# A change to a kernel

A Trainium2 kernel in raw Bass. Each change is traced through the code before it is run; then its result is given, and at the end why.

## The inputs

From the reference program:

~~~python
D_MODEL = 1024
BATCH = 1
SEQ = 256
DEPTH = 1
D_MIX = D_MODEL
ATT_WIDTH = D_MIX // 2
POOL_WIDTH = D_MIX - ATT_WIDTH
HEAD_DIM = 64
N_HEADS = ATT_WIDTH // HEAD_DIM
IDX_HEADS = 4
IDX_DIM = 64
IDX_ROPE_DIM = 32
INDEX_TOPK = 256
POOL_WINDOWS = (2, 4, 8, 16)
N_POOL_GROUPS = len(POOL_WINDOWS)
POOL_CH = POOL_WIDTH // N_POOL_GROUPS
D_FF = 2816
ROPE_THETA = 10000.0
NORM_EPS = 1e-6
Q_BLOCK = 128
IN_SPLITS = (ATT_WIDTH, ATT_WIDTH, ATT_WIDTH, IDX_HEADS * IDX_DIM, IDX_DIM, IDX_HEADS, POOL_WIDTH)
IN_COLS = sum(IN_SPLITS)
CHUNK = 128
A_WIDTH = D_MODEL
A_HEADS = 8
A_HEAD_DIM = A_WIDTH // A_HEADS
B_WIDTH = D_MODEL
B_GROUPS = 16
B_GROUP_DIM = B_WIDTH // B_GROUPS
CONV_WIDTH = 3
D_FF_2 = ((8 * D_MODEL // 3 + 127) // 128) * 128
N_IN = 2 * A_WIDTH + 3 * B_WIDTH + 2 * D_MODEL
EPS = 1e-6
_drawn_inputs = setup_inputs
def setup_inputs(seed=0):
    out = dict(first_inputs(seed))
    for name, value in second_inputs(seed + 1).items():
        if name != "x":
            out[name + "_2"] = value
    return out
def setup_inputs(seed=0):
    import zlib
    import numpy as np
    out = dict(_drawn_inputs(seed))
    spreads = {}
    factors = {'ffn1_norm': 2.995,
     'q_norm': 8.0,
     'k_norm': 8.0,
     'ffn2_norm': 6.077,
     'sgu_norm_2': 36.528,
     'sgu_b_2': 33.128,
     'ffn2_norm_2': 29.32,
     'pool_scale': 3.932,
     'ffn1_norm_2': 8.0,
     'mix_norm_2': 4.77}
    for name, (base, spread) in spreads.items():
        noise = np.random.default_rng([zlib.crc32(name.encode()), seed]).standard_normal(out[name].shape)
        drawn = base * np.exp(spread * noise) if base else spread * noise
        out[name] = __import__('jax').numpy.asarray(drawn.astype(out[name].dtype))
    for name, factor in factors.items():
        out[name] = (out[name] * factor).astype(out[name].dtype)
    return out
~~~

## The kernel

This version passes the check below. Parts that the changes do not touch are left out, as marked.

~~~python
from contextlib import ExitStack
import numpy as np
import concourse.bass as bass
from concourse import mybir
F32 = mybir.dt.float32
F32R = mybir.dt.float32r
BF16 = mybir.dt.bfloat16
ALU = mybir.AluOpType
ACT = mybir.ActivationFunctionType
AX = mybir.AxisListType
P = 128
D = 1024
S = 256
KC = D // P
TT = S // P
FF = 2816
FC = FF // P
HEADS, HD = 8, 64
ATT = HEADS * HD
PAIRS = ATT // P
IH, ID, IROT = 4, 64, 32
TOPK = 64
POOLS = (2, 4, 8, 16)
THETA = 10000.0
EPS = 1e-6
SGU_HEADS = 8
CONV = 3
BW = 1024
HALF = BW // 2
RING = 4
IDX_W = IH * ID + ID + IH
IDX_K = BW // IDX_W
IDX_B = -(-KC // IDX_K)
TOK_K = BW // 512
TOK_B = KC // TOK_K
FFN_B = 3 * FC
UP_B = 2 * FC
LEAD = 6
LOOPED = FC - LEAD
MIX1_B = 4 * TOK_B + IDX_B + KC
CONV_B, GATE_B = 3 * KC, 4 * KC
MIX2_B = 2 * TOK_B + CONV_B + KC + GATE_B + KC
START = np.cumsum([0, FFN_B, MIX1_B, FFN_B, FFN_B, MIX2_B, FFN_B]).tolist()
BLOCKS = START[-1]
X_NEW = np.cumsum([0, KC, 4, KC, KC, 4, KC]).tolist()
COLS = {"ffn1": 0, "mix": 8, "ffn2": 16, "ffn1_2": 24, "mix_2": 32, "ffn2_2": 40, "final": 48, "sgu": 56,
        "conv": 64, "pool": 88}
NCOLS = 92
PHASE_GAIN = ["ffn1", "mix", "ffn2", "ffn1_2", "mix_2", "ffn2_2", "final"]
C_COS, C_SIN, C_ICOS, C_ISIN, C_ID, C_BAND = 0, 128, 256, 288, 320, 448
NCONST = 448 + 2 * 4 * 256
UNSEL, NEG, MASKED = -3.0e38, -2.0e38, -1.0e30
def build(nc, stream, x_in, cols_in, rows_in, const_in, sgu_w_in, pool_w_in, out):
    ctx = ExitStack()
    with ctx:
        def sb(name, shape, dt=F32):
            return ctx.enter_context(nc.sbuf_tensor(name, shape, dt))
        def sem(name):
            return ctx.enter_context(nc.semaphore(name))
        w_raw = sb("w_raw", [P, RING, BW])
        w_hi = sb("w_hi", [P, RING, BW], F32R)
        w_lo = sb("w_lo", [P, RING, BW], F32R)
# ... lines 63 to 134 left out
        pair = [ctx.enter_context(nc.psum_tensor(f"pair{i}", [P, 2, 512], F32)) for i in range(4)]
        bank = [pair[i // 2][:, i % 2, :] for i in range(8)]
        ident = const[:, C_ID:C_ID + P]
        def acc(m):
            return bank[m // 2][:, (m % 2) * S:(m % 2 + 1) * S]
        arrived = [sem(f"arrived{i}") for i in range(RING)]
        half_arrived = [sem(f"half_arrived{i}") for i in range(2)]
        half_hi_done = sem("half_hi_done")
        half_split = sem("half_split")
        w_hi_done = sem("w_hi_done")
        w_split = sem("w_split")
        w_used = sem("w_used")
        x_loaded = [sem(f"x_loaded{c}") for c in range(4)]
        cols_loaded = sem("cols_loaded")
        const_loaded = sem("const_loaded")
        rows_loaded = sem("rows_loaded")
        sgu_loaded = sem("sgu_loaded")
        pool_loaded = sem("pool_loaded")
        spare_set = sem("spare_set")
# ... lines 154 to 249 left out
        diagonal_done = sem("diagonal_done")
        spread_done = sem("spread_done")
        stored = sem("stored")
        block = ctx.enter_context(nc.Block())
        @block.sync
        def _(sp):
            for n in range(2):
                sp.dma_start(w_raw[:, n, 0:HALF], stream[n, :, 0:HALF]).then_inc(half_arrived[n], 16)
            for n in range(2):
                sp.dma_start(w_raw[:, n, HALF:BW], stream[n, :, HALF:BW]).then_inc(arrived[n], 16)
            for c in range(2, 4):
                sp.dma_start(x[:, 2 * c:2 * c + 2, :], x_in[:, 2 * c:2 * c + 2, :]).then_inc(x_loaded[c], 16)
            for n in range(2, RING):
                sp.dma_start(w_raw[:, n, :], stream[n]).then_inc(arrived[n], 16)
            with sp.Fori(1, BLOCKS // RING) as i:
                for j in range(RING):
                    sp.wait_ge(w_split, RING * i + (j - RING + 1))
                    sp.dma_start(w_raw[:, j, :],
                                 stream[bass.ds(RING * i + j, 1), :, :].rearrange("a p c -> p (a c)")
                                 ).then_inc(arrived[j], 16)
            for n in range(BLOCKS // RING * RING, BLOCKS):
                sp.wait_ge(w_split, n - RING + 1)
                sp.dma_start(w_raw[:, n % RING, :], stream[n]).then_inc(arrived[n % RING], 16)
            for c in range(4):
                sp.wait_ge(out_ready, c + 1)
                sp.dma_start(out[:, 2 * c:2 * c + 2, :], x_sq[:, 2 * c:2 * c + 2, :]).then_inc(stored, 16)
            sp.wait_ge(stored, 64)
        @block.gpsimd
        def _(pool):
# ... lines 279 to 281 left out
            def add_squares(p):
                for k in range(1, KC):
                    pool.wait_ge(x_sq_done, KC * p + k + 1)
                    if k > 1:
                        pool.wait_ge(x_sq_added, (KC - 1) * p + k - 1)
                    nc.gpsimd.tensor_tensor(x_sq[:, 0, :], x_sq[:, 0, :], x_sq[:, k, :], ALU.add).then_inc(x_sq_added, 1)
            def hidden_lo(e):
                for f in range(FC):
                    pool.wait_ge(hid_hi_done, FC * e + f + 1)
                    nc.gpsimd.tensor_tensor(hid_lo[:, f, :], hid_b[:, f % 2, :], hid_hi[:, f, :].bitcast(F32),
                                            ALU.subtract).then_inc(hid_split, 1)
            add_squares(0)
            pool.dma_start(const[:], const_in).then_inc(const_loaded, 16)
# ... lines 295 to 315 left out
            def terms_together(a):
                pool.wait_ge(qk_sin, 4 * (a + 1))
                pool.wait_ge(qk_cos, 2 * (a + 1))
                for t in range(TT):
                    nc.gpsimd.tensor_tensor(qk_b[:, 2 * a + t, :], qk_b[:, 2 * a + t, :], qk_a[:, 2 * a + t, :],
                                            ALU.add).then_inc(qk_roped, 1)
# ... lines 322 to 328 left out
            def conv_lo(m):
                pool.wait_ge(yb_hi_done, m + 1)
                nc.gpsimd.tensor_tensor(yb_lo[:, m, :], conv_y, yb_hi[:, m, :].bitcast(F32), ALU.subtract).then_inc(yb_split, 1)
            def scale_gate_b(m):
                pool.wait_ge(gb_added, m + 1)
                nc.gpsimd.tensor_tensor(gb_s, gb_s, rstd[:], ALU.mult).then_inc(gb_scaled, 1)
# ... lines 335 to 347 left out
            for m in range(KC):
                pool.wait_ge(mix_hi_done, 4 + HEADS + m + 1)
                nc.gpsimd.tensor_tensor(mix_lo[:, m, :], merged, mix_hi[:, m, :].bitcast(F32), ALU.subtract).then_inc(mix_split, 1)
            add_squares(5)
            hidden_lo(3)
        @block.scalar
        def _(act):
            def split(n, i=0, per=0):
                if n >= BLOCKS:
                    return
                slot = n % RING
                act.wait_ge(arrived[slot], 16 * (n // RING + 1) + 16 * (per // RING) * i)
                if n >= RING:
                    act.wait_ge(w_used, n - RING + 1 + per * i)
                nc.scalar.activation(w_hi[:, slot, :], w_raw[:, slot, :], ACT.Copy).then_inc(w_hi_done, 1)
            def square(p, k):
                nc.scalar.activation(x_sq[:, k, :], x[:, k, :], ACT.Square).then_inc(x_sq_done, 1)
            def input_hi(p, k):
                g = COLS[PHASE_GAIN[p]] + k
                nc.scalar.activation(x_hi[:, k, :], x[:, k, :], ACT.Identity, scale=cols[:, g:g + 1]).then_inc(x_hi_done, 1)
            def gained(k):
                g = COLS["final"] + k
                nc.scalar.activation(x[:, k, :], x[:, k, :], ACT.Identity, scale=cols[:, g:g + 1]).then_inc(x_gained, 1)
            def first_input():
                for c in range(4):
                    act.wait_ge(x_loaded[c], 16)
                    input_hi(0, 2 * c)
                    input_hi(0, 2 * c + 1)
                    if c == 1:
                        for n in range(2):
                            act.wait_ge(arrived[n], 16)
                            nc.scalar.activation(w_hi[:, n, HALF:BW], w_raw[:, n, HALF:BW], ACT.Copy).then_inc(w_hi_done, 1)
                    if 1 <= c < 3:
                        square(0, 2 * c - 2)
                        square(0, 2 * c - 1)
                split(2)
                for k in range(4, KC):
                    square(0, k)
            def paired_input(p):
                for c in range(4):
                    act.wait_ge(x_new, X_NEW[p - 1] + c + 1)
                    input_hi(p, 2 * c)
                    input_hi(p, 2 * c + 1)
                    if 1 <= c < 3:
                        square(p, 2 * c - 2)
                        square(p, 2 * c - 1)
                split(START[p] + 2)
                for k in range(4, KC):
                    square(p, k)
            def rms_root(p):
                act.wait_ge(ms_done, p + 1)
                nc.scalar.activation(root[:], ms[:], ACT.Sqrt).then_inc(root_done, 1)
            def ffn(e, n0, p):
                for b in range(3, 8):
                    split(n0 + b)
                rms_root(p)
                def fetch(f, j, i=0):
                    act.wait_ge(w_used, n0 + 2 * f + 2 + 8 * i)
                    nc.scalar.activation(low_s[:], pair[j][:, :, S:2 * S], ACT.Copy).then_inc(low_copied, 1)
                def gate(f):
                    act.wait_ge(gate_scaled, FC * e + 1 + f)
                    nc.scalar.activation(silu, gate_s, ACT.Silu).then_inc(silu_done, 1)
                def hidden(f, i=0):
                    act.wait_ge(hid_done, FC * e + 1 + f + 4 * i)
                    nc.scalar.activation(hid_hi[:, bass.ds(4 * i + f, 1), :], hid_b[:, f % 2, :].unsqueeze(1),
                                         ACT.Copy).then_inc(hid_hi_done, 1)
                def step(f, i=0):
                    fetch(f - 2, f % 4, i)
                    hidden(f - 3, i)
                    split(n0 + 2 * f + 2, i, 8)
                    gate(4 * i + (f - 2))
                    split(n0 + 2 * f + 3, i, 8)
                fetch(0, 2)
                split(n0 + 8)
                gate(0)
                fetch(1, 3)
                hidden(0)
                split(n0 + 9)
                gate(1)
                for f in range(4, LEAD):
                    step(f)
                with act.Fori(0, LOOPED // 4) as i:
                    for j in range(4):
                        step(LEAD + j, i)
                fetch(FC - 2, FC % 4)
                hidden(FC - 3)
                split(n0 + UP_B + 2)
                gate(FC - 2)
                fetch(FC - 1, (FC + 1) % 4)
                hidden(FC - 2)
                gate(FC - 1)
                split(n0 + UP_B + 3)
                hidden(FC - 1)
                def output(m):
                    act.wait_ge(x_new, X_NEW[p] + m + 1)
                    if p < 5:
                        input_hi(p + 1, m)
                    square(p + 1, m)
                    if p == 5:
                        act.wait_ge(x_sq_done, KC * 6 + m + 1)
                        gained(m)
                if p == 5:
                    act.wait_ge(spare_set, 1)
                    nc.scalar.activation(spare[:], zeros[:, 0:1], ACT.Sqrt).then_inc(spare_set, 1)
                for b in range(1, FC):
                    split(n0 + UP_B + b + 3)
                    for m in range(KC - 1):
                        if DOWN_LAST[m] == b - 1:
                            output(m)
                output(KC - 1)
            def attention_mixer(n0, p):
# ... lines 459 to 463 left out
                def tokens_out(dst, src, used, done):
                    act.wait_ge(w_used, n0 + used)
                    for t in range(TT):
                        nc.scalar.activation(dst[t], src[t], ACT.Identity, scale=r_col[:, t:t + 1]).then_inc(done, 1)
                def token_squares(a):
                    act.wait_ge(qk_cos, 2 * a + 2)
                    act.wait_ge(qk_sin, 4 * a + 4)
                    for t in range(TT):
                        nc.scalar.activation(q_tok[:, 2 * a + t, :], bank[4 + 2 * a + t][:, :], ACT.Square,
                                             scale=r_col[:, t:t + 1]).then_inc(qk_sq, 1)
# ... lines 474 to 492 left out
                act.wait_ge(idx_T, 1)
                nc.scalar.activation(qiT[:].rearrange("p c s -> p (c s)"), bank[6][:, :], ACT.Copy).then_inc(idx_T_copied, 1)
                nc.scalar.activation(kiT[:], bank[7][:, 0:S], ACT.Copy).then_inc(idx_T_copied, 1)
                split(n0 + 16)
                split(n0 + 17)
# ... lines 498 to 507 left out
                for g in range(4):
                    act.wait_ge(pool_mean, g // 2 + 1)
                    nc.scalar.activation(pool_in[:, g, :], bank[2 + g // 2][:, (g % 2) * S:(g % 2 + 1) * S],
                                         ACT.Copy).then_inc(pool_mean_copied, 1)
                split(n0 + 20)
                for g in range(4):
# ... lines 514 to 521 left out
                for b in range(4):
                    act.wait_ge(qk_T, b + 1)
                    nc.scalar.activation((qT, kT)[b // 2][:, 2 * (b % 2):2 * (b % 2) + 2, :],
                                         bank[(6, 7, 4, 5)[b]][:].rearrange("p (c s) -> p c s", c=2),
                                         ACT.Copy).then_inc(qk_T_copied, 1)
                for s in range(1, HEADS + 4):
                    if s >= 4:
# ... lines 529 to 531 left out
                        nc.scalar.activation(mix_hi[lo:lo + HD, hd // 2, :], bank[7][lo:lo + HD, 0:S],
                                             ACT.Copy).then_inc(mix_hi_done, 1)
                    if 3 <= s <= HEADS + 2:
                        hd = s - 3
# ... lines 536 to 538 left out
                        nc.scalar.activation(probT[:, hd % 2, :], bank[6][:, 0:3 * P],
                                             ACT.Copy).then_inc(probT_copied, 1)
                    if s <= HEADS:
                        hd = s - 1
# ... lines 543 to 552 left out
            def gated_mixer(n0, p):
# ... lines 554 to 570 left out
                def high_gate_b(m):
                    act.wait_ge(w_used, n0 + 8 + 3 * m + 3)
                    nc.scalar.activation(gb_low, bank[4 * (m % 2) + 2][:, S:2 * S], ACT.Copy).then_inc(gb_copied, 1)
                def first_tap(m):
                    act.wait_ge(conv_read, m + 1)
                    nc.scalar.activation(conv_a, conv_in[:, 0:S], ACT.Identity,
                                         scale=cols[:, COLS["conv"] + m:COLS["conv"] + m + 1]).then_inc(tap_done, 1)
                def conv_hi(m):
                    act.wait_ge(conv_done, m + 1)
                    nc.scalar.activation(yb_hi[:, m, :], conv_y, ACT.Copy).then_inc(yb_hi_done, 1)
                for m in range(KC):
                    b = n0 + 8 + 3 * m
# ... lines 583 to 587 left out
                    act.wait_ge(w_used, b + 2)
                    nc.scalar.activation(low_s[:], pair[2 * (m % 2)][:, :, S:2 * S], ACT.Copy).then_inc(cx_copied, 1)
                    if m:
                        conv_hi(m - 1)
# ... lines 592 to 600 left out
                def u_act(m):
                    act.wait_ge(u_scaled, m + 1)
                    nc.scalar.activation(u_s[:, m, :], u_s[:, m, :], ACT.Gelu_apprx_tanh).then_inc(u_gelu, 1)
                def ya_part(m):
                    act.wait_ge(ya_done, m + 1)
                    nc.scalar.activation(ya_hi[:, m, :], u_s[:, m, :], ACT.Copy).then_inc(ya_hi_done, 1)
                for m in range(3):
                    u_act(m)
# ... lines 609 to 626 left out
                for m in range(KC):
# ... lines 628 to 630 left out
                    act.wait_ge(w_used, b + 2)
                    nc.scalar.activation(low_s[:], pair[j][:, :, S:2 * S], ACT.Copy).then_inc(gates_copied, 1)
                    split(b + 5)
                    act.wait_ge(gates_scaled, m + 1)
                    nc.scalar.activation(sig, gates, ACT.Sigmoid).then_inc(sig_done, 1)
                    split(b + 6)
                    act.wait_ge(w_used, b + 4)
                    nc.scalar.activation(hid_b[:], pair[j + 1][:, :, S:2 * S], ACT.Copy).then_inc(y_copied, 1)
                    split(b + 7)
                    act.wait_ge(merged_done, m + 1)
                    nc.scalar.activation(mix_hi[:, m, :], merged, ACT.Copy).then_inc(mix_hi_done, 1)
                for b in range(76, 82):
                    split(n0 + b)
            act.dma_start(x[:, 0:2, :], x_in[:, 0:2, :]).then_inc(x_loaded[0], 16)
            act.dma_start(cols[:], cols_in).then_inc(cols_loaded, 16)
            act.dma_start(x[:, 2:4, :], x_in[:, 2:4, :]).then_inc(x_loaded[1], 16)
            act.wait_ge(filled, 1)
            nc.scalar.activation(spare[:], zeros[:, 0:1], ACT.Copy).then_inc(spare_set, 1)
            for n in range(2):
                act.wait_ge(half_arrived[n], 16)
                nc.scalar.activation(w_hi[:, n, 0:HALF], w_raw[:, n, 0:HALF], ACT.Copy).then_inc(half_hi_done, 1)
            act.wait_ge(cols_loaded, 16)
            first_input()
            ffn(0, START[0], 0)
            attention_mixer(START[1], 1)
            paired_input(2)
            ffn(1, START[2], 2)
            ffn(2, START[3], 3)
# ... lines 659 to 664 left out
        def _(dve):
            steps = [0]
            def step(ins):
                steps[0] += 1
                ins.then_inc(dve_step, 1)
                dve.wait_ge(dve_step, steps[0])
            def split(n, i=0, per=0):
                if n >= BLOCKS:
                    return
                slot = n % RING
                dve.wait_ge(w_hi_done, n + 1 + per * i)
                nc.vector.tensor_tensor(w_lo[:, slot, :], w_raw[:, slot, :], w_hi[:, slot, :].bitcast(F32),
                                        ALU.subtract).then_inc(w_split, 1)
            def input_lo(p, k):
                g = COLS[PHASE_GAIN[p]]
                dve.wait_ge(x_hi_done, 8 * p + k + 1)
                nc.vector.scalar_tensor_tensor(x_lo[:, k, :], x[:, k, :], cols[:, g + k:g + k + 1],
                                               x_hi[:, k, :].bitcast(F32), ALU.mult, ALU.subtract).then_inc(x_split, 1)
            def residual(p):
                for c in range(4):
                    if c < 3:
                        dve.wait_ge(acc_done, 3 * (p // 3) + c + 1)
                    else:
                        dve.wait_ge(w_used, START[p + 1])
                    two = x[:, 2 * c:2 * c + 2, :].rearrange("p a s -> p (a s)")
                    nc.vector.tensor_tensor(two, bank[c][:, :], two, ALU.add).then_inc(x_new, 1)
                    if c:
                        input_lo(p + 1, 2 * c - 2)
                        input_lo(p + 1, 2 * c - 1)
                input_lo(p + 1, KC - 2)
                input_lo(p + 1, KC - 1)
                split(START[p + 1] + 2)
            def inv_root(ms_ap, root_ap, nt, r):
                step(nc.vector.reciprocal(r, root_ap))
                step(nc.vector.scalar_tensor_tensor(nt, ms_ap, -0.5, r, ALU.mult, ALU.mult))
                step(nc.vector.tensor_tensor(nt, nt, r, ALU.mult))
                return nc.vector.scalar_tensor_tensor(r, nt, 1.5, r, ALU.add, ALU.mult)
            def mean_square(p):
                dve.wait_ge(sumsq_done, p + 1)
                nc.vector.tensor_scalar(ms[:], bank[STAT[p]][:, 0:S], 1.0 / D, EPS, ALU.mult, ALU.add).then_inc(ms_done, 1)
            def inverse_root(p):
                dve.wait_ge(root_done, p + 1)
                inv_root(ms[:], root[:], newton[:], rstd[:]).then_inc(rstd_done, 1)
                dve.wait_ge(rstd_done, p + 1)
            def rms(p):
                mean_square(p)
                inverse_root(p)
            def token_scales(n):
                dve.wait_ge(rT_done, n)
                for t in range(TT):
                    last = nc.vector.tensor_copy(r_col[:, t:t + 1], bank[2][:, t * P:t * P + 1])
                    step(last)
                nc.vector.tensor_scalar(r_col16[:], r_col[:], IH ** -0.5 * ID ** -0.5, None,
                                        ALU.mult).then_inc(r_col_done, 1)
            def ffn(e, n0, p):
                for b in range(3, 7):
                    split(n0 + b)
                mean_square(p)
                split(n0 + 7)
                inverse_root(p)
                def add(f, j, reused=True):
                    if reused:
                        dve.wait_ge(hid_done, FC * e + f)
                    dve.wait_ge(low_copied, FC * e + 1 + f)
                    nc.vector.tensor_tensor(sum_s, pair[j][:, :, 0:S], low_s[:], ALU.add).then_inc(parts_added, 1)
                    dve.wait_ge(parts_added, FC * e + 1 + f)
                    nc.vector.tensor_tensor(gate_s, gate_s, rstd[:], ALU.mult).then_inc(gate_scaled, 1)
                def product(f, slot, reused=True):
                    dve.wait_ge(silu_done, FC * e + 1 + f)
                    if reused:
                        dve.wait_ge(hid_split, FC * e + f - 1)
                    nc.vector.tensor_tensor(hid_b[:, slot, :], silu, up_s, ALU.mult).then_inc(hid_done, 1)
                def step(f, i=0):
                    add(4 * i + (f - 2), f % 4)
                    split(n0 + 2 * f + 2, i, 8)
                    product(4 * i + (f - 2), f % 2)
                    split(n0 + 2 * f + 3, i, 8)
                add(0, 2, e > 0)
                split(n0 + 8)
                product(0, 0, e > 0)
                add(1, 3)
                split(n0 + 9)
                product(1, 1, e > 0)
                for f in range(4, LEAD):
                    step(f)
                with dve.Fori(0, LOOPED // 4) as i:
                    for j in range(4):
                        step(LEAD + j, i)
# ... lines 753 to 758 left out
                def output(m):
                    if DOWN_ENDS[m]:
                        dve.wait_ge(w_used, n0 + UP_B + DOWN_LAST[m] + 1)
                    else:
                        dve.wait_ge(down_done, (KC - 2) * e + m + 1 - sum(DOWN_ENDS[:m]))
                    y_s = y_b[:, m % 2, :]
                    nc.vector.tensor_reduce(y_s, bank[m % 4].rearrange("p (a s) -> p s a", a=2), AX.X,
                                            ALU.add).then_inc(down_read, 1)
                    dve.wait_ge(down_read, KC * e + m + 1)
                    nc.vector.scalar_tensor_tensor(y_s, y_s, 0.5, rstd[:], ALU.mult, ALU.mult).then_inc(y_scaled, 1)
                    dve.wait_ge(y_scaled, KC * e + m + 1)
                    nc.vector.tensor_tensor(x[:, m, :], x[:, m, :], y_s, ALU.add).then_inc(x_new, 1)
# ... lines 771 to 780 left out
            def attention_mixer(n0, p):
# ... lines 782 to 786 left out
                def heads_of(tile):
                    return tile.rearrange("p (h d) -> p h d", d=HD)
                def rotation_terms(a):
                    dve.wait_ge(w_used, n0 + 4 * a + 4)
                    h = HD // 2
                    for t in range(TT):
                        src, dst = heads_of(bank[4 + 2 * a + t]), heads_of(qk_b[:, 2 * a + t, :])
                        nc.vector.tensor_tensor(heads_of(qk_a[:, 2 * a + t, :]), src,
                                                rope_c[:, a, t, :].unsqueeze(1).to_broadcast([P, HEADS, HD]),
                                                ALU.mult).then_inc(qk_cos, 1)
                        for lo, hi in ((0, h), (h, 0)):
                            nc.vector.tensor_tensor(dst[:, :, lo:lo + h], src[:, :, hi:hi + h],
                                                    rope_s[:, a, t, lo:lo + h].unsqueeze(1).to_broadcast([P, HEADS, h]),
                                                    ALU.mult).then_inc(qk_sin, 1)
                def token_square_sums(a):
                    dve.wait_ge(qk_sq, 2 * a + 2)
                    step(nc.vector.tensor_reduce(qk_ss[:, 16 * a:16 * a + 16],
                                                 q_tok[:, 2 * a:2 * a + 2, :].rearrange("p t (h d) -> p (t h) d", d=HD),
                                                 AX.X, ALU.add))
# ... lines 806 to 828 left out
                step(nc.vector.tensor_tensor(t4, x1, sin, ALU.mult))
                nc.vector.tensor_tensor(x1, t1, t2, ALU.subtract).then_inc(idx_roped, 1)
                nc.vector.tensor_tensor(x2, t3, t4, ALU.add).then_inc(idx_roped, 1)
                split(n0 + 13)
# ... lines 833 to 848 left out
                for hd in range(IH):
                    for t in range(TT):
# ... lines 851 to 855 left out
                        else:
                            dve.wait_ge(score_sum, TT * hd + t - 1)
                            last = nc.vector.scalar_tensor_tensor(dst, rel[t][:, hd, :], w, dst, ALU.mult, ALU.add)
                        last.then_inc(score_done if hd == IH - 1 else score_sum, 1)
                split(n0 + 17)
                def top_round(r):
                    for t in range(TT):
                        if r:
                            dve.wait_ge(top_taken, TT * (r - 1) + t + 1)
                        else:
                            dve.wait_ge(score_done, t + 1)
                        nc.vector.max(top8[:, t, :], score[:, t, 0:(t + 1) * P]).then_inc(top_found, 1)
                    for t in range(TT):
                        dve.wait_ge(top_found, TT * r + t + 1)
                        nc.vector.match_replace(score[:, t, 0:(t + 1) * P], top8[:, t, :], score[:, t, 0:(t + 1) * P],
                                                UNSEL).then_inc(top_taken, 1)
# ... lines 872 to 877 left out
                for g in range(4):
                    dve.wait_ge(mix_hi_done, 2 * (g // 2) + 2)
                    nc.vector.scalar_tensor_tensor(mix_lo[:, PAIRS + g, :],
                                                   bank[2 + g // 2][:, (g % 2) * S:(g % 2 + 1) * S],
                                                   cols[:, COLS["pool"] + g:COLS["pool"] + g + 1],
                                                   mix_hi[:, PAIRS + g, :].bitcast(F32), ALU.mult,
                                                   ALU.subtract).then_inc(mix_split, 1)
                top_round(4)
                top_round(5)
# ... lines 887 to 901 left out
                for s in range(1, HEADS + 4):
# ... lines 903 to 911 left out
                    if s >= 4:
# ... lines 913 to 915 left out
                        nc.vector.tensor_tensor(mix_lo[lo:lo + HD, hd // 2, :], bank[7][lo:lo + HD, 0:S],
                                                mix_hi[lo:lo + HD, hd // 2, :].bitcast(F32),
                                                ALU.subtract).then_inc(mix_split, 1)
                    if 2 <= s <= HEADS + 1:
                        hd = s - 2
# ... lines 921 to 929 left out
            def gated_mixer(n0, p):
# ... lines 931 to 940 left out
                def tap(m, k):
                    g = COLS["conv"] + k * KC + m
                    return cols[:, g:g + 1]
                def conv_input(m):
                    dve.wait_ge(gc_scaled, m + 1)
                    nc.vector.tensor_tensor(conv_in[:, 1:S + 1], xb_s, gc_s, ALU.mult).then_inc(conv_read, 1)
                def other_taps(m):
                    dve.wait_ge(tap_done, m + 1)
                    for k in (1, 2):
                        if k == 2:
                            dve.wait_ge(conv_mid, 2 * m + 1)
                        nc.vector.scalar_tensor_tensor(conv_a, conv_in[:, k:S + k], tap(m, k), conv_a, ALU.mult,
                                                       ALU.add).then_inc(conv_mid, 1)
                def add_gate_b(m):
                    dve.wait_ge(gb_copied, m + 1)
                    nc.vector.tensor_tensor(gb_s, bank[4 * (m % 2) + 2][:, 0:S], gb_low, ALU.add).then_inc(gb_added, 1)
                def conv_output(m):
                    dve.wait_ge(gb_scaled, m + 1)
                    dve.wait_ge(conv_mid, 2 * m + 2)
                    if m:
                        dve.wait_ge(yb_split, m)
                    nc.vector.tensor_tensor(conv_y, conv_a, gb_s, ALU.mult).then_inc(conv_done, 1)
# ... lines 963 to 993 left out
                def u_scale(m):
                    dve.wait_ge(w_used, n0 + 32 + m + 1)
                    nc.vector.tensor_tensor(u_s[:, m, :], bank[4 + (m + 3) % 4][:, 0:S], rstd[:], ALU.mult).then_inc(u_scaled, 1)
                def ya_part(m):
                    dve.wait_ge(ya_hi_done, m + 1)
                    nc.vector.tensor_tensor(ya_lo[:, m, :], u_s[:, m, :], ya_hi[:, m, :].bitcast(F32),
                                            ALU.subtract).then_inc(ya_split, 1)
                u_scale(0)
                split(n0 + 36)
# ... lines 1003 to 1053 left out
                        dve.wait_ge(mix_split, 4 + HEADS + m)
                    nc.vector.tensor_tensor(merged, branch[:, 0:S], branch[:, S:2 * S], ALU.add).then_inc(merged_done, 1)
                    split(b + 7)
                for b in range(76, 82):
                    split(n0 + b)
                residual(p)
            for n in range(2):
                dve.wait_ge(half_hi_done, n + 1)
                nc.vector.tensor_tensor(w_lo[:, n, 0:HALF], w_raw[:, n, 0:HALF], w_hi[:, n, 0:HALF].bitcast(F32),
                                        ALU.subtract).then_inc(half_split, 1)
            for k in range(4):
                input_lo(0, k)
            for n in range(2):
                dve.wait_ge(w_hi_done, n + 1)
                nc.vector.tensor_tensor(w_lo[:, n, HALF:BW], w_raw[:, n, HALF:BW], w_hi[:, n, HALF:BW].bitcast(F32),
                                        ALU.subtract).then_inc(w_split, 1)
            for k in range(4, KC):
                input_lo(0, k)
            split(2)
            ffn(0, START[0], 0)
# ... lines 1074 to 1092 left out
        def _(pe):
            def three(dst, a_hi, a_lo, b_hi, b_lo, first, last):
                nc.tensor.matmul(dst, a_hi, b_hi, start=first, stop=False, skip_group_check=True)
                nc.tensor.matmul(dst, a_hi, b_lo, start=False, stop=False, skip_group_check=True)
                return nc.tensor.matmul(dst, a_lo, b_hi, start=False, stop=last, skip_group_check=True)
            def both(dst, a_hi, a_lo, b_hl, first, last):
                nc.tensor.matmul(dst, a_hi, b_hl.rearrange("p a s -> p (a s)"), start=first, stop=False, skip_group_check=True)
                return nc.tensor.matmul(dst[:, 0:S], a_lo, b_hl[:, 0, :], start=False, stop=last, skip_group_check=True)
            def wide_block(n, dst, b_hl, i=0, per=0):
                slot = n % RING
                pe.wait_ge(w_split, n + 1 + per * i)
                for k in range(KC):
                    w = slice(k * P, (k + 1) * P)
                    last = both(dst[:], w_hi[:, slot, w], w_lo[:, slot, w], b_hl[:, k, :, :], k == 0, k == KC - 1)
                last.then_inc(w_used, 1)
            def feature_block(n, dst, b_hi, b_lo, i=0, per=0, p=None, ready=None):
                slot = n % RING
                pe.wait_ge(w_split, n + 1 + per * i)
                for k in range(KC):
                    if p is not None:
                        pe.wait_ge(x_split, 8 * p + k + 1)
                    if ready is not None:
                        pe.wait_ge(ready, k + 1)
                    w = slice(k * P, (k + 1) * P)
                    last = three(dst, w_hi[:, slot, w], w_lo[:, slot, w], b_hi[:, k, :], b_lo[:, k, :], k == 0, k == KC - 1)
                last.then_inc(w_used, 1)
            def token_block(n, b, per_block, width, dst, p=None):
                slot = n % RING
                pe.wait_ge(w_split, n + 1)
                for kk in range(min(per_block, KC - b * per_block)):
                    k = b * per_block + kk
                    if p is not None:
                        pe.wait_ge(x_split, 8 * p + k + 1)
                    for t in range(TT):
                        tok, w = slice(t * P, (t + 1) * P), slice(kk * width, (kk + 1) * width)
                        last = three(dst[t][:, 0:width], x_hi[:, k, tok], x_lo[:, k, tok], w_hi[:, slot, w],
                                     w_lo[:, slot, w], k == 0, k == KC - 1)
                last.then_inc(w_used, 1)
            def chunk_block(n, b_hi, b_lo, i=0, per=0, first=False, part=range(KC)):
                slot = n % RING
                pe.wait_ge(w_split, n + 1 + per * i)
                for m in part:
                    w = slice(m * P, (m + 1) * P)
                    last = three(acc(m), w_hi[:, slot, w], w_lo[:, slot, w], b_hi, b_lo, first and m % 2 == 0, False)
                    if m == KC - 1:
                        last.then_inc(w_used, 1)
            def last_chunk(n, b_hi, b_lo):
                slot = n % RING
                pe.wait_ge(w_split, n + 1)
                for m in range(KC):
                    w = slice(m * P, (m + 1) * P)
                    last = three(acc(m), w_hi[:, slot, w], w_lo[:, slot, w], b_hi, b_lo, False, True)
                    if m % 2 and m < KC - 1:
                        last.then_inc(acc_done, 1)
                last.then_inc(w_used, 1)
            def sum_squares(p):
                pe.wait_ge(x_sq_added, (KC - 1) * (p + 1))
                nc.tensor.matmul(bank[STAT[p]][:, 0:S], ones[:], x_sq[:, 0, :], start=True, stop=True,
                                 skip_group_check=True).then_inc(sumsq_done, 1)
            def token_scales(p):
                pe.wait_ge(rstd_done, p + 1)
                for t in range(TT):
                    last = nc.tensor.transpose(bank[2][:, t * P:(t + 1) * P], rstd[:, t * P:(t + 1) * P], ident)
                last.then_inc(rT_done, 1)
            def ffn(e, n0, p):
                if p == 0:
                    pe.wait_ge(half_split, 2)
                for k in range(KC):
                    if k == (KC // 2 if p == 0 else 0):
                        pe.wait_ge(w_split, n0 + 2)
                    pe.wait_ge(x_split, 8 * p + k + 1)
                    w = slice(k * P, (k + 1) * P)
                    for c in range(2):
                        slot = (n0 + c) % RING
                        last = both(bank[4 + c][:, :], w_hi[:, slot, w], w_lo[:, slot, w], x_hl[:, k, :, :], k == 0, k == KC - 1)
                        if k == KC - 1:
                            last.then_inc(w_used, 1)
                wide_block(n0 + 2, bank[6], x_hl)
                wide_block(n0 + 3, bank[7], x_hl)
                sum_squares(p)
                def chunk(f, j, i=0):
                    wide_block(n0 + 2 * f, bank[2 * j], x_hl, i, 8)
                    wide_block(n0 + 2 * f + 1, bank[2 * j + 1], x_hl, i, 8)
                for f in range(2, LEAD):
                    if f == 3:
                        pe.wait_ge(ms_done, p + 1)
                    elif f >= 4:
                        pe.wait_ge(parts_added, FC * e + f - 3)
                    chunk(f, (f + 2) % 4)
                with pe.Fori(0, LOOPED // 4) as i:
                    for j in range(4):
                        pe.wait_ge(parts_added, 4 * i + (FC * e + LEAD + j - 3))
                        chunk(LEAD + j, j, i)
                for m in range(KC):
                    if m == 0:
                        pe.wait_ge(parts_added, FC * e + FC - 3)
                    elif m == 2:
                        pe.wait_ge(parts_added, FC * e + FC - 2)
                    elif m >= 4:
                        pe.wait_ge(down_read, KC * e + m - 3)
                    for k in range(FC):
                        tile = FC * m + k
                        n, w = n0 + UP_B + tile // KC, slice(tile % KC * P, (tile % KC + 1) * P)
                        if tile % KC == 0:
                            pe.wait_ge(w_split, n + 1)
                        if m == 0:
                            pe.wait_ge(hid_split, FC * e + k + 1)
                        last = both(bank[m % 4][:, :], w_hi[:, n % RING, w], w_lo[:, n % RING, w], hid_hl[:, k, :, :], k == 0,
                                    k == FC - 1)
                        if tile % KC == KC - 1:
                            last.then_inc(w_used, 1)
                        elif k == FC - 1:
                            last.then_inc(down_done, 1)
            def attention_mixer(n0, p):
# ... lines 1207 to 1258 left out
                pe.wait_ge(rel_done, 4)
                def pooled(g, part=range(KC)):
                    chunk_block(n0 + 19 + g, mix_hi[:, PAIRS + g, :], mix_lo[:, PAIRS + g, :], first=(g == 0), part=part)
                pooled(0)
# ... lines 1263 to 1378 left out
            for k in range(KC):
                pe.wait_ge(x_sq_done, KC * 6 + k + 1)
                for t in range(TT):
                    last = nc.tensor.matmul(bank[4][:, t:t + 1], x_sq[:, k, t * P:(t + 1) * P], ones[:, 0:1],
                                            start=(k == 0 and t == 0), stop=(k == KC - 1), skip_group_check=True)
            last.then_inc(sumsq_done, 1)
            for t in range(TT):
                pe.wait_ge(diagonal_done, t + 1)
                last = nc.tensor.matmul(bank[5][:, t * P:(t + 1) * P], ones[:], newton[:, t * P:(t + 1) * P],
                                        start=True, stop=True, skip_group_check=True)
            last.then_inc(spread_done, 1)
MIX1_SPLITS = (1, 2, 4, 7, 9)
DOWN_LAST = [((m + 1) * FC - 1) // KC for m in range(KC)]
DOWN_ENDS = [((m + 1) * FC) % KC == 0 for m in range(KC)]
STAT = [3, 3, 3, 3, 3, 3, 4]
WARM = 16
def _cols(a):
    return np.asarray(a, np.float32).reshape(-1, P).T
def _features(w):
    return w.reshape(KC, P, -1, P).transpose(2, 1, 0, 3).reshape(-1, P, BW)
def _tokens(w, per_block):
    width = w.shape[1]
    n = -(-KC // per_block)
    out = np.zeros((n, P, BW), np.float32)
    for k in range(KC):
        b, j = divmod(k, per_block)
        out[b, :, j * width:(j + 1) * width] = w[k * P:(k + 1) * P]
    return out
def _chunks(w):
    return w.reshape(-1, P, BW)
def _ffn(gate, up, down):
    g, u = _features(gate), _features(up)
    d = down.reshape(FC, P, KC, P).transpose(2, 0, 1, 3).reshape(FC, KC, P, P).transpose(0, 2, 1, 3).reshape(FC, P, BW)
    return np.concatenate([np.stack([w[f] for f in range(FC) for w in (g, u)]), d])
# ... lines 1413 to 1415 left out
    def tables(half):
        inv = np.float32(THETA) ** (-np.arange(half, dtype=np.float32) / np.float32(half))
        ang = pos[:, None] * inv[None, :]
        return np.cos(ang), np.sin(ang)
# ... lines 1420 to 1434 left out
def kernel(**inputs):
# ... lines 1436 to 1445 left out
    stream = np.concatenate([
        _ffn(w1["ffn1_w_gate"], w1["ffn1_w_up"], w1["ffn1_w_down"]),
        _tokens(wi[:, 0:ATT], TOK_K), _tokens(wi[:, ATT:2 * ATT], TOK_K), _tokens(wi[:, 3 * ATT:n_idx], IDX_K),
        _tokens(wi[:, n_idx:], TOK_K), _tokens(wi[:, 2 * ATT:3 * ATT], TOK_K), wo[4:], wo[:4],
        _ffn(w1["ffn2_w_gate"], w1["ffn2_w_up"], w1["ffn2_w_down"]),
        _ffn(up1[:, :FF], up1[:, FF:], w1["ffn1_w_out_2"]),
# ... lines 1452 to 1472 left out
    args = [nc.dram_tensor(k, v.shape, F32, kind="ExternalInput").ap() for k, v in arrays.items()]
    args.append(nc.dram_tensor("out", (P, KC, S), F32, kind="ExternalOutput").ap())
# ... lines 1475 to 1479 left out
~~~

## The check

Each version is built for the chip and then run in the instruction-level simulator with its race detector on. The run must end, and the outputs must be finite and agree with the reference within bounds. A version can fail by a data race, a semaphore race, a deadlock, NaN or inf, wrong values, a read of memory that it has not written, or a refusal by the build. The simulator fills memory that was never written with NaN and refuses most reads of bytes that still belong to an earlier tile.

## Change 1, to the kernel above

~~~diff
--- before.py
+++ after.py
@@ -26,7 +26,7 @@
 SGU_HEADS = 8
 CONV = 3
 BW = 1024
-HALF = BW // 2
+HALF, QUARTER = BW // 2, BW // 4
 RING = 4
 IDX_W = IH * ID + ID + IH
 IDX_K = BW // IDX_W
@@ -138,13 +138,14 @@
         def acc(m):
             return bank[m // 2][:, (m % 2) * S:(m % 2 + 1) * S]
         arrived = [sem(f"arrived{i}") for i in range(RING)]
-        half_arrived = [sem(f"half_arrived{i}") for i in range(2)]
-        half_hi_done = sem("half_hi_done")
-        half_split = sem("half_split")
+        quarter_arrived = [sem(f"quarter_arrived{i}") for i in range(2)]
+        quarter_hi_done = sem("quarter_hi_done")
+        quarter_split = sem("quarter_split")
         w_hi_done = sem("w_hi_done")
         w_split = sem("w_split")
         w_used = sem("w_used")
-        x_loaded = [sem(f"x_loaded{c}") for c in range(4)]
+        x_first = [sem(f"x_first{k}") for k in range(2)]
+        x_loaded = [sem(f"x_loaded{c}") for c in range(1, 4)]
         cols_loaded = sem("cols_loaded")
         const_loaded = sem("const_loaded")
         rows_loaded = sem("rows_loaded")
@@ -253,12 +254,13 @@
         block = ctx.enter_context(nc.Block())
         @block.sync
         def _(sp):
-            for n in range(2):
-                sp.dma_start(w_raw[:, n, 0:HALF], stream[n, :, 0:HALF]).then_inc(half_arrived[n], 16)
+            for q in range(2):
+                for n in range(2):
+                    part = slice(q * QUARTER, (q + 1) * QUARTER)
+                    sp.dma_start(w_raw[:, n, part], stream[n, :, part]).then_inc(quarter_arrived[n], 16)
             for n in range(2):
                 sp.dma_start(w_raw[:, n, HALF:BW], stream[n, :, HALF:BW]).then_inc(arrived[n], 16)
-            for c in range(2, 4):
-                sp.dma_start(x[:, 2 * c:2 * c + 2, :], x_in[:, 2 * c:2 * c + 2, :]).then_inc(x_loaded[c], 16)
+            sp.dma_start(x[:, 6:8, :], x_in[:, 6:8, :]).then_inc(x_loaded[2], 16)
             for n in range(2, RING):
                 sp.dma_start(w_raw[:, n, :], stream[n]).then_inc(arrived[n], 16)
             with sp.Fori(1, BLOCKS // RING) as i:
@@ -368,19 +370,32 @@
             def gained(k):
                 g = COLS["final"] + k
                 nc.scalar.activation(x[:, k, :], x[:, k, :], ACT.Identity, scale=cols[:, g:g + 1]).then_inc(x_gained, 1)
+            def first_quarter(q):
+                for n in range(2):
+                    part = slice(q * QUARTER, (q + 1) * QUARTER)
+                    act.wait_ge(quarter_arrived[n], 16 * (q + 1))
+                    nc.scalar.activation(w_hi[:, n, part], w_raw[:, n, part], ACT.Copy).then_inc(quarter_hi_done, 1)
             def first_input():
-                for c in range(4):
-                    act.wait_ge(x_loaded[c], 16)
-                    input_hi(0, 2 * c)
-                    input_hi(0, 2 * c + 1)
-                    if c == 1:
-                        for n in range(2):
-                            act.wait_ge(arrived[n], 16)
-                            nc.scalar.activation(w_hi[:, n, HALF:BW], w_raw[:, n, HALF:BW], ACT.Copy).then_inc(w_hi_done, 1)
-                    if 1 <= c < 3:
-                        square(0, 2 * c - 2)
-                        square(0, 2 * c - 1)
+                first_quarter(0)
+                act.wait_ge(cols_loaded, 16)
+                for k in range(2):
+                    act.wait_ge(x_first[k], 16)
+                    input_hi(0, k)
+                first_quarter(1)
+                act.wait_ge(x_loaded[0], 16)
+                for k in range(2, 4):
+                    input_hi(0, k)
+                for n in range(2):
+                    act.wait_ge(arrived[n], 16)
+                    nc.scalar.activation(w_hi[:, n, HALF:BW], w_raw[:, n, HALF:BW], ACT.Copy).then_inc(w_hi_done, 1)
+                for c in range(2, 4):
+                    act.wait_ge(x_loaded[c - 1], 16)
+                    for k in range(2 * c, 2 * c + 2):
+                        input_hi(0, k)
                 split(2)
+                for k in range(4):
+                    square(0, k)
+                split(3)
                 for k in range(4, KC):
                     square(0, k)
             def paired_input(p):
@@ -398,7 +413,7 @@
                 act.wait_ge(ms_done, p + 1)
                 nc.scalar.activation(root[:], ms[:], ACT.Sqrt).then_inc(root_done, 1)
             def ffn(e, n0, p):
-                for b in range(3, 8):
+                for b in range(3 if p else 4, 8 if p else 10):
                     split(n0 + b)
                 rms_root(p)
                 def fetch(f, j, i=0):
@@ -418,11 +433,13 @@
                     gate(4 * i + (f - 2))
                     split(n0 + 2 * f + 3, i, 8)
                 fetch(0, 2)
-                split(n0 + 8)
+                if p:
+                    split(n0 + 8)
                 gate(0)
                 fetch(1, 3)
                 hidden(0)
-                split(n0 + 9)
+                if p:
+                    split(n0 + 9)
                 gate(1)
                 for f in range(4, LEAD):
                     step(f)
@@ -641,15 +658,13 @@
                     nc.scalar.activation(mix_hi[:, m, :], merged, ACT.Copy).then_inc(mix_hi_done, 1)
                 for b in range(76, 82):
                     split(n0 + b)
-            act.dma_start(x[:, 0:2, :], x_in[:, 0:2, :]).then_inc(x_loaded[0], 16)
+            act.dma_start(x[:, 0, :], x_in[:, 0, :]).then_inc(x_first[0], 16)
             act.dma_start(cols[:], cols_in).then_inc(cols_loaded, 16)
-            act.dma_start(x[:, 2:4, :], x_in[:, 2:4, :]).then_inc(x_loaded[1], 16)
+            act.dma_start(x[:, 1, :], x_in[:, 1, :]).then_inc(x_first[1], 16)
+            act.dma_start(x[:, 2:4, :], x_in[:, 2:4, :]).then_inc(x_loaded[0], 16)
+            act.dma_start(x[:, 4:6, :], x_in[:, 4:6, :]).then_inc(x_loaded[1], 16)
             act.wait_ge(filled, 1)
             nc.scalar.activation(spare[:], zeros[:, 0:1], ACT.Copy).then_inc(spare_set, 1)
-            for n in range(2):
-                act.wait_ge(half_arrived[n], 16)
-                nc.scalar.activation(w_hi[:, n, 0:HALF], w_raw[:, n, 0:HALF], ACT.Copy).then_inc(half_hi_done, 1)
-            act.wait_ge(cols_loaded, 16)
             first_input()
             ffn(0, START[0], 0)
             attention_mixer(START[1], 1)
@@ -717,10 +732,10 @@
                 nc.vector.tensor_scalar(r_col16[:], r_col[:], IH ** -0.5 * ID ** -0.5, None,
                                         ALU.mult).then_inc(r_col_done, 1)
             def ffn(e, n0, p):
-                for b in range(3, 7):
+                for b in range(3, 7 if p else 9):
                     split(n0 + b)
                 mean_square(p)
-                split(n0 + 7)
+                split(n0 + (7 if p else 9))
                 inverse_root(p)
                 def add(f, j, reused=True):
                     if reused:
@@ -740,10 +755,12 @@
                     product(4 * i + (f - 2), f % 2)
                     split(n0 + 2 * f + 3, i, 8)
                 add(0, 2, e > 0)
-                split(n0 + 8)
+                if p:
+                    split(n0 + 8)
                 product(0, 0, e > 0)
                 add(1, 3)
-                split(n0 + 9)
+                if p:
+                    split(n0 + 9)
                 product(1, 1, e > 0)
                 for f in range(4, LEAD):
                     step(f)
@@ -1057,12 +1074,14 @@
                 for b in range(76, 82):
                     split(n0 + b)
                 residual(p)
-            for n in range(2):
-                dve.wait_ge(half_hi_done, n + 1)
-                nc.vector.tensor_tensor(w_lo[:, n, 0:HALF], w_raw[:, n, 0:HALF], w_hi[:, n, 0:HALF].bitcast(F32),
-                                        ALU.subtract).then_inc(half_split, 1)
-            for k in range(4):
-                input_lo(0, k)
+            for q in range(2):
+                for n in range(2):
+                    part = slice(q * QUARTER, (q + 1) * QUARTER)
+                    dve.wait_ge(quarter_hi_done, 2 * q + n + 1)
+                    nc.vector.tensor_tensor(w_lo[:, n, part], w_raw[:, n, part], w_hi[:, n, part].bitcast(F32),
+                                            ALU.subtract).then_inc(quarter_split, 1)
+                for k in range(2 * q, 2 * q + 2):
+                    input_lo(0, k)
             for n in range(2):
                 dve.wait_ge(w_hi_done, n + 1)
                 nc.vector.tensor_tensor(w_lo[:, n, HALF:BW], w_raw[:, n, HALF:BW], w_hi[:, n, HALF:BW].bitcast(F32),
@@ -1155,9 +1174,9 @@
                     last = nc.tensor.transpose(bank[2][:, t * P:(t + 1) * P], rstd[:, t * P:(t + 1) * P], ident)
                 last.then_inc(rT_done, 1)
             def ffn(e, n0, p):
-                if p == 0:
-                    pe.wait_ge(half_split, 2)
                 for k in range(KC):
+                    if p == 0 and k in (0, 2):
+                        pe.wait_ge(quarter_split, k + 2)
                     if k == (KC // 2 if p == 0 else 0):
                         pe.wait_ge(w_split, n0 + 2)
                     pe.wait_ge(x_split, 8 * p + k + 1)
@@ -1169,7 +1188,8 @@
                             last.then_inc(w_used, 1)
                 wide_block(n0 + 2, bank[6], x_hl)
                 wide_block(n0 + 3, bank[7], x_hl)
-                sum_squares(p)
+                if p:
+                    sum_squares(p)
                 def chunk(f, j, i=0):
                     wide_block(n0 + 2 * f, bank[2 * j], x_hl, i, 8)
                     wide_block(n0 + 2 * f + 1, bank[2 * j + 1], x_hl, i, 8)
@@ -1179,6 +1199,8 @@
                     elif f >= 4:
                         pe.wait_ge(parts_added, FC * e + f - 3)
                     chunk(f, (f + 2) % 4)
+                    if p == 0 and f == 2:
+                        sum_squares(p)
                 with pe.Fori(0, LOOPED // 4) as i:
                     for j in range(4):
                         pe.wait_ge(parts_added, 4 * i + (FC * e + LEAD + j - 3))
@@ -1391,7 +1413,7 @@
 DOWN_LAST = [((m + 1) * FC - 1) // KC for m in range(KC)]
 DOWN_ENDS = [((m + 1) * FC) % KC == 0 for m in range(KC)]
 STAT = [3, 3, 3, 3, 3, 3, 4]
-WARM = 16
+WARM = 12
 def _cols(a):
     return np.asarray(a, np.float32).reshape(-1, P).T
 def _features(w):
~~~

### Trace

1. Hunks in order.
   - Constants: adds `QUARTER` = 256.
   - Semaphores: `half_*` becomes `quarter_arrived[2]`, `quarter_hi_done` and `quarter_split`. `x_first[2]` is new, and `x_loaded` has three entries.
   - SP: four quarter loads of `w_raw` slots 0 and 1. The x load is now chunk 6:8 only.
   - ACT `first_input`: `first_quarter`, reordered `input_hi`, squares moved after `split(2)`, and `split(3)` moved in.
   - ACT `ffn`: phase 0 splits 4..9 before `rms_root`; splits 8 and 9 leave their later places.
   - ACT start: x goes out as 0, 1, 2:4, 4:6; the half splits and the `cols_loaded` wait leave.
   - DVE `ffn`: splits 3..8, `mean_square`, then split 9.
   - DVE start: quarter subtracts with `input_lo` between them.
   - PE `ffn`: waits on `quarter_split`; `sum_squares(0)` moves after chunk 2.
   - `WARM` goes from 16 to 12.

2. Quarter bytes. q=0 covers columns 0..255, which is k = 0,1; q=1 covers 256..511, which is k = 2,3. The DVE issues subtracts in the order (q0,n0), (q0,n1), (q1,n0), (q1,n1), each incrementing `quarter_split`. PE has `pe.wait_ge(quarter_split, k + 2)`: 2 at k=0 and 4 at k=2. At k=4 it waits for `w_split` 2, the second halves. Every `w_lo` column has its producer awaited, and `w_hi` is covered through the chain from ACT.

3. ACT to DVE count. ACT increments `quarter_hi_done` in the order (0,0), (0,1), (1,0), (1,1). DVE waits `2 * q + n + 1` = 1, 2, 3, 4. A single engine increments it in queue order, so the count names the right piece.

4. x and gains. `x_first[0]`, `x_first[1]`, `x_loaded[0]` (2:4), `x_loaded[1]` (4:6) and `x_loaded[2]` (6:8) each get one DMA of 16. `first_input` waits for each before its `input_hi`; for c = 2,3 it waits `x_loaded[1]` and `x_loaded[2]`. The removed `act.wait_ge(cols_loaded, 16)` reappears before the first `input_hi`, ahead of every read of `cols`. DVE reads `cols` only after `x_hi_done`, so it inherits that wait. The squares follow all x waits on ACT.

5. Are the SP loads awaited properly? SP issues, with no wait between:
   - q=0,n=0: `w_raw[:, 0, 0:256]`, +16 on `quarter_arrived[0]`
   - q=0,n=1: `w_raw[:, 1, 0:256]`, +16 on `quarter_arrived[1]`
   - q=1,n=0: `w_raw[:, 0, 256:512]`, +16 on `quarter_arrived[0]`
   - q=1,n=1: `w_raw[:, 1, 256:512]`, +16 on `quarter_arrived[1]`

   ACT then does `act.wait_ge(quarter_arrived[n], 16 * (q + 1))`, which is 16 for q=0, and reads `w_raw[:, n, 0:256]`. Which increments can bring `quarter_arrived[0]` to 16?

6. Both loads into slot 0 can be in flight together. The Trainium skill's page on DMA bandwidth and descriptors says that a DMA's 16 is made of increments from engines that finish independently. It adds that, with two DMAs in flight on one semaphore, a wait for the first's full count can pass before the first has landed, because the second's early completions fill the count. For slot 0, for example, 12 engines of the first load and 4 of the second give 16 while four engines' partitions of columns 0..255 are missing.

7. Does something order the second load behind the first wait? In SP's block, the next wait is `sp.wait_ge(w_split, ...)` in the loop, after the first loads have been issued. ACT's wait for 16 has no feedback to SP before the q=1 load. Sharing one issuing queue does not help: the same page states that completion is not FIFO per issuing engine. Only the wait for 32 is unambiguous, and it comes after the q=0 `activation`. The suspicion is confirmed: different increments can meet the wait for 16, for slot 0 and for slot 1 alike.

8. Contrast with the prior version. `half_arrived[n]` carried exactly one load each, and `arrived[n]` another. In the stream loop, the next load onto `arrived[j]` waits for `w_split`, which follows ACT's wait and split of the previous block. So no earlier wait in the stream had two loads open on its semaphore. `stored` collects four stores but is waited on only at the full 64. The new semaphore is the one whose intermediate value is trusted.

9. Phase 0 splits, possible deadlock. ACT issues 2, squares, 3, squares, then 4..9. `split(9)` waits for `w_used` 6, reached by blocks 0..3 and chunk 2 (blocks 4,5), with no need of `ms_done`. DVE splits 3..8: `split(8)` needs `w_hi_done` 9, so ACT needs `w_used` 5, from block 4. PE's chunk 2 needs `w_split` 6, already available. `sum_squares(0)` then needs seven Pool adds, fed by squares issued before ACT's splits 4..9. DVE's `mean_square` follows, and PE's f=3 wait is met. Chunk 3 needs `w_split` 8, done before `mean_square`. There is no cycle.

10. Bank order and counts. Chunk 2 uses j=0, banks 0 and 1; chunk 3 uses j=1, banks 2 and 3. `STAT[0]` is 3, so `sum_squares` writes bank 3 after chunk 2. The f=3 `ms_done` wait holds chunk 3 until DVE has read it. Splits still run 2, 3, ..., 9, 10 on both ACT and DVE, since the `if p` guards remove the later copies for phase 0. `w_hi_done` and `w_split` counts therefore still match the block index.

11. The code behind `WARM` is left out, as are most Pool lines; nothing rests on them. The operands are ordinary slices of the same tensors, with no legality question.

12. Weighing. The dataflow after arrival, the reordered splits and the moved statistic hold. The fault is in the first weight loads: ACT's very first semaphore wait in `first_input` is on a count that two unordered DMAs raise. It is there on every schedule as an ambiguous wait and is met before any other effect. A data race on `w_raw[:, n, 0:256]` is its consequence, but the semaphore itself is the first thing a race detector would object to. The forecast is a semaphore race on `quarter_arrived`.

Verdict before the run: it fails with a semaphore race (chance of passing: 12 in 100).

### Result

The version failed with a semaphore race.

~~~text
SemaphoreRace: Activation (I-551) waits for semaphore $104 quarter_arrived0 >= 16, which can be met by SP (I-52) (incremented it to 16) and also by SP (I-54) (incremented it to 32): on hardware the wait may pass after either.
~~~

## Trying a fix

Steps 5 to 7 found it: ACT's I-551 waits for `quarter_arrived0` >= 16, which SP's I-52 (first quarter) and I-54 (second quarter) can each meet. Slot 1 has the same slip on `quarter_arrived1`. Each of the four loads needs its own semaphore, keeping all in flight.

~~~diff
--- before.py
+++ after.py
@@ -139,5 +139,5 @@
             return bank[m // 2][:, (m % 2) * S:(m % 2 + 1) * S]
         arrived = [sem(f"arrived{i}") for i in range(RING)]
-        quarter_arrived = [sem(f"quarter_arrived{i}") for i in range(2)]
+        quarter_arrived = [sem(f"quarter_arrived{i}") for i in range(4)]
         quarter_hi_done = sem("quarter_hi_done")
         quarter_split = sem("quarter_split")
@@ -258,5 +258,5 @@
                 for n in range(2):
                     part = slice(q * QUARTER, (q + 1) * QUARTER)
-                    sp.dma_start(w_raw[:, n, part], stream[n, :, part]).then_inc(quarter_arrived[n], 16)
+                    sp.dma_start(w_raw[:, n, part], stream[n, :, part]).then_inc(quarter_arrived[2 * q + n], 16)
             for n in range(2):
                 sp.dma_start(w_raw[:, n, HALF:BW], stream[n, :, HALF:BW]).then_inc(arrived[n], 16)
@@ -374,5 +374,5 @@
                 for n in range(2):
                     part = slice(q * QUARTER, (q + 1) * QUARTER)
-                    act.wait_ge(quarter_arrived[n], 16 * (q + 1))
+                    act.wait_ge(quarter_arrived[2 * q + n], 16)
                     nc.scalar.activation(w_hi[:, n, part], w_raw[:, n, part], ACT.Copy).then_inc(quarter_hi_done, 1)
             def first_input():
~~~

With index `2 * q + n`, each `quarter_arrived` semaphore is raised by one load only, so a wait for 16 names exactly the bytes that the next `activation` reads, in both slots. Two more semaphores are used; the total rests partly on left-out lines, but the message's $104 leaves likely room below 256. The reordered splits and the moved `sum_squares` could still hide a second fault, though their counts hold in steps 9 and 10. Chance of passing: 88 in 100.

The patched version passed the check.

The pass bears out the cause and, in the simulator, that the reordered splits hid no second fault; the patched version was not run on a chip. The message names slot 0 alone; slot 1 has the same form in the code and was changed in the same patch, so no run tested it apart. The patch cures the fault: all four loads stay in flight, and it costs two semaphores. "Each of the four loads needs its own semaphore" is too strong: ACT waiting for 32 before either quarter would also do, without the early start.

## Why change 1 failed

What decides the case is a rule about loads in flight on one semaphore: an increment that a wait does not count is safe only if it is ordered after the wait or after the increments that the wait counted. The second quarter's load is ordered after neither. The Trainium skill's page on DMA bandwidth and descriptors gives the reason, engines that post their increments independently. Before the change, `half_arrived[n]` had one load each.

A chip would be exposed too: the page reports stale partitions on trn2 from this pattern. Here ACT could copy unlanded bytes of `w_raw[:, n, part]` into `w_hi`; not run.

The trace in hindsight. The forecast was right, and steps 5 to 7 decided it. Recounted: `split(9)` needs `w_used` 9 - 4 + 1 = 6, chunk 2 uses banks 0 and 1, and `STAT[0]` is 3, as steps 9 and 10 have it. The failing result does not itself test the reordered splits and the moved statistic. The patched version keeps them and passed, so in the simulator it bears out steps 9 and 10. The code behind `WARM` is left out, as step 11 says, so the text cannot trace it; the verdict did not rest on it.

To carry over. When one load is cut into several that share a semaphore, check, for each wait for an intermediate count, that every later load is ordered after the wait or after the increments that the wait counts. If one is not, order it so, give each load in flight its own semaphore, or wait only for the full total.
